# A change to a kernel

A Trainium2 kernel in raw Bass. Each change is traced through the code before it is run; then its result is given, and at the end why.

## The inputs

From the reference program:

~~~python
D_MODEL = 1024
BATCH = 1
SEQ = 512
DEPTH = 1
MIX_WIDTH = D_MODEL
HEAD_DIM = 64
ATT_WIDTH = MIX_WIDTH // 2
ATT_HEADS = ATT_WIDTH // HEAD_DIM
IDX_HEADS = 4
IDX_DIM = HEAD_DIM
TOPK_MAX = 256
Q_BLOCK = 128
ROPE_THETA = 10000.0
INDEXER_SCALE = (IDX_HEADS ** -0.5) * (IDX_DIM ** -0.5)
SSD_WIDTH = MIX_WIDTH - ATT_WIDTH
SSD_HEAD_DIM = 64
SSD_HEADS = SSD_WIDTH // SSD_HEAD_DIM
SSD_GROUPS = 2
D_STATE = 64
CONV_WIDTH = 4
CONV_CH = SSD_WIDTH + 2 * SSD_GROUPS * D_STATE
CHUNK = 128
N_GROUPS_MOE = 4
EXPERTS_PER_GROUP = 4
N_EXPERTS = N_GROUPS_MOE * EXPERTS_PER_GROUP
TOP_K_IN_GROUP = 2
EXPERT_FF = 256
ALPHA = (2 * DEPTH) ** 0.25
BETA = (8 * DEPTH) ** -0.25
LN_EPS = 1e-5
IN_SPLIT_SIZES = (ATT_WIDTH, HEAD_DIM, HEAD_DIM, IDX_HEADS * IDX_DIM, IDX_DIM, IDX_HEADS, SSD_WIDTH, CONV_CH, SSD_HEADS)
IN_WIDTH = sum(IN_SPLIT_SIZES)
IN_SPLIT_POINTS = tuple(int(v) for v in np.cumsum(IN_SPLIT_SIZES)[:-1])
DEPTH_2 = 2
MEM_LEN = 256
RNN_WIDTH = D_MODEL
def setup_inputs(seed=0):
    out = dict(first_inputs(seed))
    for name, value in second_inputs(seed + 1).items():
        if name != "x":
            out[name + "_2"] = value
    return out
def setup_inputs(seed=0):
    import zlib
    import numpy as np
    out = dict(_drawn_inputs(seed))
    spreads = {}
    factors = {'conv_b': 5.777,
     'b_route_group': 18.599,
     'b_route_expert': 8.0,
     'conv_b_2': 6.6,
     'b_rg_2': 200.0,
     'b_ig_2': 64.0,
     'sinks_2': 24.508}
    for name, (base, spread) in spreads.items():
        noise = np.random.default_rng([zlib.crc32(name.encode()), seed]).standard_normal(out[name].shape)
        drawn = base * np.exp(spread * noise) if base else spread * noise
        out[name] = jnp.asarray(drawn.astype(out[name].dtype))
    for name, factor in factors.items():
        out[name] = (out[name] * factor).astype(out[name].dtype)
    return out
~~~

## The kernel

This version passes the check below. Parts that the changes do not touch are left out, as marked.

~~~python
from contextlib import ExitStack
import numpy as np
import concourse.bass as bass
from concourse import mybir
ALU = mybir.AluOpType
ACT = mybir.ActivationFunctionType
F32 = mybir.dt.float32
F32R = mybir.dt.float32r
I32 = mybir.dt.int32
AX = mybir.AxisListType
P = 128
T = 512
NT = T // P
D = 1024
KD = D // P
# ... lines 16 to 25 left out
LAYERS, MEM = 2, 256
ALPHA2 = 4 ** 0.25
Q_HEADS2, KV_HEADS2, X_HEADS = 16, 2, 4
# ... lines 29 to 35 stand in the diff
L_BASE = N_FIRST
SLABS = L_BASE + LAYERS * N_LAYER
# ... lines 38 to 41 left out
ROW = D + PER_GROUP
# ... lines 43 to 51 left out
PHASE_SEMS = (
# ... lines 53 to 58 left out
    "hi_ready", "lo_ready",
    "chunk_ready",
    "small_products", "turned",
    "scores", "scores_read", "maxima",
    "probs",
# ... lines 64 to 71 stand in the diff
    "sp_in", "sp_exp", "sp_sum", "sp_log", "sp_done",
    "cumulated", "decay_in", "decays", "tokens_x",
# ... lines 74 to 121 left out
def build(nc, A, out):
# ... lines 123 to 133 left out
    w_hi = place("w_hi", [P, RING, SLAB], F32R)
    w_lo = place("w_lo", [P, RING, SLAB], F32R)
    rows = place("rows", [P, NT, ROW])
    res = rows[:, :, 0:D]
    x_at = top[0]
    x_hi = place("x_hi", [P, KD, T], F32R)
    x_lo = place("x_lo", [P, KD, T], F32R)
    const_at = top[0]
    const = place("const", [P, NCONST])
    gain = place("gain", [P, 2, D])
# ... lines 144 to 149 left out
    stats = place("stats", [P, NT, 2, 6])
# ... lines 151 to 153 left out
    shift = place("shift", [P, NT])
# ... lines 155 to 172 left out
    slots = place("slots", [P, 8])
# ... lines 174 to 180 left out
    for name, width in CONSTS:
# ... lines 182 to 184 left out
    ps = nc.alloc_psum_tensor("ps", [P, 8, 512], F32)
# ... lines 186 to 209 left out
    oh1 = place("oh1", [P, KD, T], F32R, 0)
    ol1 = place("ol1", [P, KD, T], F32R, 16)
# ... lines 212 to 297 left out
    with ExitStack() as ctx:
        def sem(name):
            return ctx.enter_context(nc.semaphore(name))
        s = {name: sem(name) for name in PHASE_SEMS}
# ... lines 302 to 304 left out
        raw_landed = [sem(f"raw_landed{i}") for i in range(RING)]
        hi_done, lo_done, slab_used = sem("hi_done"), sem("lo_done"), sem("slab_used")
# ... lines 307 to 313 stand in the diff
        mem_landed, mem_turned, mem_copied = sem("mem_landed"), sem("mem_turned"), sem("mem_copied")
        kv_landed = [sem(f"kv_landed{i}") for i in range(KV_LANDINGS)]
        kv_half, kv_full, kv_out = sem("kv_half"), sem("kv_full"), sem("kv_out")
        kv_stored = [sem(f"kv_stored{i}") for i in range(4)]
        block_landed = [sem("block_landed0"), sem("block_landed1")]
# ... lines 319 to 326 left out
        def f_pair(v, c0, width=256):
            for h in range(2):
                yield v[:, 4 * h:4 * h + 4, c0:c0 + width]
        def rows_of(v, ks_, c0=0):
# ... lines 331 to 378 left out
        def _(sync):
            slab = Count()
            def load(src):
                slot = slab.n % RING
# ... lines 383 to 416 left out
            def load_up(u, half):
                ks_ = slice(4 * half, 4 * half + 4)
# ... lines 419 to 459 left out
            for l in range(LAYERS):
# ... lines 461 to 469 stand in the diff
                pool.wait_ge(hi_done, value)
                pool.tensor_tensor(w_lo[:, slot, :], w_raw[:, slot, :], w_hi[:, slot, :].bitcast(F32),
                                   ALU.subtract).then_inc(lo_done, 1)
            pool.wait_ge(blanked, 1)
            for b in range(BLOCKS):
                pool.dma_start(xs[b * P:b * P + P, :], gain[:, :, :].rearrange("p a n -> p (a n)")[:, 0:ROW])\
                    .then_inc(cleared, 16)
            for n in range(N_FIRST):
                low(n % RING, n + 1)
# ... lines 479 to 483 left out
            for t in range(NT):
                pool.indirect_dma_start(ysum[:, t, :], None, ys, bass.IndirectOffsetOnAxis(slot_no[:, t:t + 1], 0))\
# ... lines 486 to 491 stand in the diff
            used_later = [False]
            def mm(o, a, b, first=True, last=True, inc=None):
                ins = pe.matmul(o, a, b, start=first, stop=last)
                if inc is not None:
                    assert not used_later[0]
                    ins.then_inc(s[inc], 1)
                elif used_later[0]:
                    ins.then_inc(slab_used, 1)
                    used_later[0] = False
                return ins
            def flip(o, a, inc=None):
                n = a.shape[0]
                ins = pe.transpose(o, a, ident[:n, :n])
                if inc is not None:
                    assert not used_later[0]
                    ins.then_inc(s[inc], 1)
                elif used_later[0]:
                    ins.then_inc(slab_used, 1)
                    used_later[0] = False
            def flush():
                if used_later[0]:
                    pe.drain().then_inc(slab_used, 1)
                    used_later[0] = False
            def barrier():
                flush()
                pe.drain().then_inc(arrived, 1)
                pe.wait_ge(go[phase.n % 2], 1)
                pe.drain()
                phase.n += 1
            def take():
                pe.wait_ge(lo_done, slab.at(1))
                slab.n += 1
                return (slab.n - 1) % RING
            def three(o, ah, al, bh, bl, first, last, inc=None):
                mm(o, ah, bh, first, False)
                mm(o, al, bh, False, False)
                return mm(o, ah, bl, False, last, inc)
            def three_t(o, xh, xl, wh, wl, first, last, inc=None):
                mm(o, xh, wh, first, False)
                mm(o, xh, wl, False, False)
                return mm(o, xl, wh, False, last, inc)
            def pair_f(banks, xh, xl, width=256, nt=T, inc="products", follow=False, base=0):
                if follow:
                    order = ((0, 0), (0, 1), (1, 0), (1, 1), (0, 2), (1, 2), (0, 3), (1, 3))
                else:
                    order = tuple((c, kk) for c in range(2) for kk in range(4))
                for h in range(2):
                    slot = take()
                    for c, kk in order:
                        m = (P, width - P)[c]
                        k, col, end = 4 * h + kk, kk * width + c * P, kk == 3
                        if follow and c == 0:
                            pe.wait_ge(s["lo_ready"], base + k + 1)
                        ins = three(ps[:m, banks[c], 0:nt], w_hi[:, slot, col:col + m], w_lo[:, slot, col:col + m],
                                    xh[:, k, 0:nt], xl[:, k, 0:nt], k == 0, k == 7,
                                    inc if (h == 1 and end) else None)
# ... lines 548 to 575 stand in the diff
                    col = k * width
                    if follow:
                        pe.wait_ge(s["lo_ready"], k + 1)
                    three(ps[:, bank, :], w_hi[:, slot, col:col + P], w_lo[:, slot, col:col + P], x_hi[:, k, :],
                          x_lo[:, k, :], k == 0, k == KD - 1, "narrow_products" if k == KD - 1 else None)
                used_later[0] = True
            def narrow_to_tokens(bank, width):
# ... lines 583 to 586 left out
            def kv(f):
                u, half = f // 2, f % 2
# ... lines 589 to 599 left out
                ins.then_inc(kv_full if half else kv_half, 1)
# ... lines 601 to 608 left out
            def to_features(src, tiles=NT, second=None):
                for k in range(KD):
                    if second is not None and k == KD // 2:
                        pe.wait_ge(second, 16)
                    for t in range(tiles):
# ... lines 614 to 626 stand in the diff
                    if u > last:
                        return
# ... lines 629 to 631 left out
                def transposes(u):
                    n = width(units[u]) // P
# ... lines 634 to 697 left out
            for j in range(4):
                slot = take()
                for t in range(NT):
                    for kk in range(2):
                        k, tk, wk = 2 * j + kk, slice(t * P, t * P + P), slice(kk * 512, kk * 512 + 512)
# ... lines 703 to 721 left out
            attention(UNITS1, width1, sc1, pt1, scores1, lambda unit, h, j: vt1[:, j, :], by_head=True,
                      beside=lambda: kv(3), before_values=lambda: pe.wait_ge(kv_out, 2))
# ... lines 724 to 743 left out
            for c in range(NT):
# ... lines 745 to 763 left out
                for g in range(S_GROUPS):
                    pe.wait_ge(s["decayed"], 2 * c + g + 1)
                    for h in range(4):
                        q = (g * 4 + h) * HD
                        mm(ps[:, 4, q:q + HD], lm[:, g, h, :], xdt[:, c, q:q + HD],
                           inc="chunk_products" if (h == 3 and g == 1) else None)
# ... lines 770 to 838 left out
            def down(u):
# ... lines 840 to 844 left out
                for k in range(2):
                    fk = slice(k * P, k * P + P)
                    for half in range(2):
                        wk = slice(k * SLAB + 512 * half, k * SLAB + 512 * half + 512)
# ... lines 849 to 878 left out
            pe.sem_inc(s["products"], NT)
# ... lines 880 to 883 left out
            kv(31)
# ... lines 885 to 891 stand in the diff
                    smalls[0] += 1
# ... lines 893 to 895 left out
                def turn(source, evacuated):
                    bank = small_bank()
                    pe.wait_ge(s["evacuated"], evacuated)
                    mm(bank, consts["rot2"], source, inc="small_products")
# ... lines 900 to 920 left out
                def scores2(u, unit):
                    i, p = unit
                    lo, w = max(i - 1, 0) * P, width2(unit)
# ... lines 924 to 926 left out
                last = len(UNITS2) - 1
# ... lines 928 to 971 left out
                for g in range(2):
                    for h in range(2):
                        slot = take()
                        for q in range(4):
# ... lines 976 to 978 left out
                            for kk in range(2):
                                k, col = 4 * h + 2 * blk + kk, (2 * blk + kk) * 256 + c * P
# ... lines 981 to 1018 left out
                pe.wait_ge(s["lo_ready"], KD)
# ... lines 1020 to 1022 left out
                for half, (c0, n) in enumerate(FF_HALVES):
                    for p in range(n // 2):
# ... lines 1025 to 1030 left out
                        if half and p < 2:
                            pe.wait_ge(s["first_half_summed"], 2 * p + 2)
                        elif p >= 2:
                            pe.wait_ge(s["hidden"], 2 * (pairs - 1))
                        pair_f((b + 2, b + 3), x_hi, x_lo, inc="ups_full")
                        pairs += 1
                    flush()
                    pe.wait_ge(s["hidden_lo"], 2 * pairs)
# ... lines 1039 to 1045 stand in the diff
            slab, phase = Count(), Count()
            links = [0]
            def link(ins):
                links[0] += 1
                ins.then_inc(s["act_link"], 1)
                act.wait_ge(s["act_link"], links[0])
            def barrier():
                act.drain().then_inc(arrived, 1)
                act.wait_ge(go[phase.n % 2], 1)
                act.drain()
                phase.n += 1
                links[0] = 0
            def split(count):
                for _ in range(count):
                    n = slab.n
                    act.wait_ge(raw_landed[n % RING], 16 * (n // RING + 1))
                    if n >= RING:
                        act.wait_ge(slab_used, slab.at(1 - RING))
                    act.activation(w_hi[:, n % RING, :], w_raw[:, n % RING, :], ACT.Copy).then_inc(hi_done, 1)
                    slab.n += 1
# ... lines 1066 to 1068 left out
            def high_parts(hi, nt=T, affine=None, base=0):
                for k in range(KD):
                    act.wait_ge(s["transposed"], base + k + 1)
                    if affine is None:
# ... lines 1073 to 1080 stand in the diff
                    act.wait_ge(s["maxima"], u + 1)
                    if u >= 4:
                        act.wait_ge(s["values_read"], u - 3)
                    for h in range(2):
                        act.activation(sc[:, u % 2, h, 0:w], sc[:, u % 2, h, 0:w], ACT.Exp,
                                       bias=nmax[:, u % 4, h:h + 1], accum_out=den[:, u % 4, h:h + 1])\
# ... lines 1087 to 1106 left out
            def softplus(e, x, log, u):
                act.wait_ge(s["sp_in"], 1)
                act.activation(e, x, ACT.Exp, scale=-1.0).then_inc(s["sp_exp"], 1)
                act.wait_ge(s["sp_sum"], 1)
                act.activation(log, u, ACT.Ln).then_inc(s["sp_log"], 1)
            def kv_store(u):
# ... lines 1113 to 1117 left out
                act.activation(kv_staged(u)[:, :], ps[:, KV_BANK[u], :], ACT.Copy).then_inc(kv_out, 1)
                act.wait_ge(kv_out, u + 1)
                act.dma_start(kvs[u // 8, u % 8], kv_staged(u)[:, :]).then_inc(kv_stored[u % 4], 16)
            def per_feature(name, l):
                return A[name + "_f"][l]
# ... lines 1123 to 1139 stand in the diff
            act.dma_start(const[:, 0:P], A["tables"][:, 0:P]).then_inc(first_landed, 16)
            x = A["x"][0].rearrange("(t p) d -> p t d", p=P)
            for h in range(2):
                act.dma_start(res[:, :, 512 * h:512 * h + 512], x[:, :, 512 * h:512 * h + 512]).then_inc(x_landed[h], 16)
            act.dma_start(const[:, P:NCONST], A["tables"][:, P:NCONST]).then_inc(start, 16)
            high_parts(x_hi)
            split(RING)
            act.wait_ge(start, 16)
            barrier()
            for j in range(8):
                m = 68 if j == 7 else P
                act.wait_ge(s["products"], j + 1)
                act.activation(pf[:m, j, :], ps[:m, j, :], ACT.Copy).then_inc(s["evacuated"], 1)
# ... lines 1153 to 1155 left out
            act.wait_ge(s["products"], 11)
            tv = ps[:, 2, :].rearrange("p (t n) -> p t n", t=NT)
            act.activation(vt1[:, :, :], tv[:, :, HD:2 * HD], ACT.Copy)
            act.wait_ge(s["products"], 12)
# ... lines 1160 to 1200 left out
            for c in range(6):
                act.activation(xc1[:, c, :], pf[:, 8 + c, :], ACT.Identity, scale=taps[:, 3, c:c + 1],
                               bias=tap_bias[:, c:c + 1]).then_inc(s["taps0"], 1)
# ... lines 1204 to 1224 left out
            for j in range(2 * NT):
# ... lines 1226 to 1228 left out
                for h in range(4):
                    col = (j // 2) * 8 + (j % 2) * 4 + h
# ... lines 1231 to 1246 left out
            for k in range(KD):
                act.wait_ge(s["transposed"], k + 1)
                act.activation(xt[:, k, :], ps[:, k, :], ACT.Identity, scale=gain_f[:, 0, k:k + 1],
                               bias=gain_f[:, 1, k:k + 1]).then_inc(s["hi_ready"], 1)
# ... lines 1251 to 1282 left out
            act.activation(xblk[:, 0, D:ROW], ps[:, 7, 0:PER_GROUP], ACT.Copy).then_inc(s["first_gates_copied"], 1)
            for step in range(1, UNITS + 1):
# ... lines 1285 to 1297 left out
                act.activation(eh[:, u % 2, :], ps[:, 4, 0:256], ACT.Copy).then_inc(s["hidden_h"], 1)
# ... lines 1299 to 1304 left out
            assert slab.n == L_BASE, slab.n
            load_norm("ln2_g", "ln2_b", 0)
            act.wait_ge(s["params_landed"], 16 * 10)
            barrier()
            kv_store(13)
# ... lines 1310 to 1317 stand in the diff
                     (gate_bias[:, 1, :], per_feature("b_ig_2", l)),
                     (lam[:, 0, :], per_feature("lru_lambda_2", l)),
# ... lines 1320 to 1323 left out
                for j in range(10):
                    act.wait_ge(s["products"], NT + j + 1)
                    dst = qf[:, j - 2, :] if j >= 2 else (kr[:, :] if j == 0 else vr[:, :])
                    act.activation(dst, ps[:, (j % 6), :], ACT.Copy).then_inc(s["evacuated"], 1)
                    if j % 2:
                        split(2)
                for x in range(len(UNITS2) + 4):
                    if x < len(UNITS2):
                        w = width2(UNITS2[x])
                        act.wait_ge(s["maxima"], x + 1)
                        for h in range(2):
                            act.activation(sc2[:, x % 4, h, 0:w + 1], sc2[:, x % 4, h, 0:w + 1], ACT.Exp,
                                           bias=nmax[:, x % 4, h:h + 1], accum_out=den[:, x % 4, h:h + 1])\
                               .then_inc(s["probs"], 1)
                    u = x - 1
                    if 0 <= u < len(UNITS2):
                        w = width2(UNITS2[u])
                        act.wait_ge(s["sums_inverted"], u + 1)
                        act.activation(sc2[:, u % 4, 1, 0:w], sc2[:, u % 4, 1, 0:w], ACT.Copy,
                                       scale=rden[:, u % 4, 1:2]).then_inc(s["divided_too"], 1)
# ... lines 1344 to 1371 left out
                for j in range(8):
# ... lines 1373 to 1376 left out
                    act.activation(xc2[:, j, :], t4[:, j % 4, :], ACT.Identity, scale=taps[:, 3, j:j + 1],
                                   bias=tap_bias[:, j:j + 1]).then_inc(s["taps0"], 1)
# ... lines 1379 to 1411 left out
                for p in range(4):
                    for j in (2 * p, 2 * p + 1):
                        act.wait_ge(s["products"], 24 + j + 1)
# ... lines 1415 to 1417 left out
                for j in range(8):
                    act.wait_ge(s["chunk_ready"], j + 1)
                    act.activation(yh[:, j, :], xc2[:, j, :], ACT.Copy).then_inc(s["hi_ready"], 1)
# ... lines 1421 to 1423 left out
                for p in range(4):
                    gates_of(p, 4 * p - 4 if p >= 2 else None)
                    split(2)
                    for j in (2 * p, 2 * p + 1):
                        act.wait_ge(s["chunk_ready"], j + 1)
                        act.activation(mh[:, j, :], mg[:, j, :], ACT.Copy).then_inc(s["hi_ready"], 1)
                    if p >= 2:
                        split(2)
# ... lines 1432 to 1440 stand in the diff
                load((kc[:, :, :].rearrange("p (u c) n -> p u (c n)", c=2), kvs[l, 0:4].rearrange("u p n -> p u n")),
                     *((vc[:, t, :].rearrange("p (u n) -> p u n", u=4),
                        kvs[l, 4:8].rearrange("u p (t n) -> t p u n", t=2)[t]) for t in range(2)))
                for j in range(8):
                    act.wait_ge(s["products"], NT + j + 1)
                    act.activation(qc[:, j, :], ps[:, j, :], ACT.Copy).then_inc(s["evacuated"], 1)
                    if j % 2:
                        split(2)
                act.wait_ge(s["params_landed"], 16 * 4 + 16 * 3)
                barrier()
                attention(UNITS3, width3, sc3, pt3)
# ... lines 1452 to 1460 stand in the diff
                    for p in range(n // 2):
# ... lines 1462 to 1469 left out
                        for c in range(2):
                            act.wait_ge(s["hidden"], 2 * pairs + c + 1)
                            act.activation(fh[:, 2 * p + c, :], fhd[:, c, :], ACT.Copy).then_inc(s["hidden_hi"], 1)
                        split(2)
                        pairs += 1
                    if half == 0:
                        load_norm("ln3_g_2", "ln3_b_2", l)
# ... lines 1477 to 1485 stand in the diff
            links = [0]
            def link(ins):
                links[0] += 1
                ins.then_inc(s["dve_link"], 1)
                dve.wait_ge(s["dve_link"], links[0])
            def barrier():
                dve.wait_ge(arrived, 2)
                dve.drain()
                dve.sem_clear(phase_range)
                dve.sem_clear(arrived)
                dve.sem_clear(go[1 - phase.n % 2])
# ... lines 1497 to 1505 stand in the diff
                return lambda k: ps[:, k, 0:nt]
# ... lines 1507 to 1510 left out
            def attention(units, width, sc, mask_of, scale, out_of, by_head=False):
                def front(u):
# ... lines 1513 to 1519 left out
                    if mask is None:
                        dve.tensor_scalar(dst, src, scale, None, ALU.mult).then_inc(s["scores_read"], 1)
# ... lines 1522 to 1542 left out
            def softplus_end(x, e, u, log, tmp, to):
# ... lines 1544 to 1547 left out
                link(dve.tensor_tensor(tmp, e, tmp, ALU.subtract))
                link(dve.reciprocal(to, u))
                link(dve.tensor_tensor(tmp, tmp, to, ALU.mult))
                dve.wait_ge(s["sp_log"], 1)
# ... lines 1552 to 1569 stand in the diff
                def second(t):
# ... lines 1571 to 1579 stand in the diff
                first(0)
                for t in range(1, NT):
                    first(t)
                    second(t - 1)
                second(NT - 1)
            def residual_gain(scale=None):
                for t in range(NT):
                    ins = dve.tensor_tensor(res[:, t, :], res[:, t, :], gain[:, 0, :], ALU.mult)
                link(ins)
                for t in range(NT):
                    ins = dve.tensor_tensor(res[:, t, :], res[:, t, :], gain[:, 1, :], ALU.add)
                link(ins)
                if scale is not None:
                    link(dve.tensor_scalar(res[:, :, :], res[:, :, :], scale, None, ALU.mult))
            dve.memset(gain[:, :, :], 0.0).then_inc(blanked, 1)
# ... lines 1595 to 1600 left out
            for j, c in enumerate((0, 1, 2, 3, 5, 6)):
                dve.wait_ge(s["products"], j + 1)
# ... lines 1603 to 1606 left out
            for c, plain, turned, ready in ((4, 6, 7, 11), (7, 0, 1, 12)):
                dve.wait_ge(s["products"], ready)
# ... lines 1609 to 1689 left out
            for c in range(NT):
# ... lines 1691 to 1714 left out
                link(dve.tensor_tensor(ot1[:, c, 512:D], yt[:, :], zt[:, c, :], ALU.mult))
                link(dve.scalar_tensor_tensor(sq[:, :], ot1[:, c, 512:D], 1.0, ot1[:, c, 512:D], ALU.mult, ALU.mult,
                                              accum_out=mv[:, c, 0:1]))
            dve.tensor_scalar(mv[:, :, 0], mv[:, :, 0], 1.0 / 512, EPS, ALU.mult, ALU.add).then_inc(s["variance"], 1)
            dve.wait_ge(s["deviation"], 1)
            link(dve.reciprocal(rdev[:, :], dev[:, :]))
# ... lines 1721 to 1727 stand in the diff
            dve.wait_ge(s["hi_ready"], 1)
            for t in range(NT):
                ins = dve.tensor_tensor(res[:, t, :], res[:, t, :], gain[:, 0, :], ALU.mult)
            link(ins)
            for t in range(NT):
                ins = dve.tensor_tensor(res[:, t, :], res[:, t, :], gain[:, 1, :], ALU.add)
# ... lines 1734 to 1749 left out
            dve.tensor_tensor(g_exp, g_log, one4(g_max, 4), ALU.subtract).then_inc(s["gate_in"], 1)
# ... lines 1751 to 1817 left out
            dve.tensor_tensor(rows[:, :, D:ROW], hot1, hot2, ALU.add).then_inc(s["slots_ready"], 1)
# ... lines 1819 to 1842 left out
            def add_experts(t):
                dve.wait_ge(gathered, 16 * NT)
                dve.scalar_tensor_tensor(res[:, t, :], res[:, t, :], ALPHA1, ysum[:, t, :], ALU.mult, ALU.add)\
# ... lines 1846 to 1852 stand in the diff
                softplus_end(lam[:, 0, :], lam[:, 2, :], lam[:, 3, :], lam[:, 4, :], lam[:, 5, :], lam[:, 6, :])
# ... lines 1854 to 1947 left out
                def low(j):
                    dve.wait_ge(s["hi_ready"], 8 + j + 1)
# ... lines 1950 to 1961 left out
                for p in range(4):
                    b = 4 * (p % 2)
                    for c in range(2):
                        j = 2 * p + c
                        dve.wait_ge(s["evacuated"], j + 1)
                        dve.wait_ge(s["products"], (4 * p - 2 if p >= 2 else 2 * p) + c + 1)
# ... lines 1968 to 1971 left out
                    for j in (2 * p, 2 * p + 1):
                        dve.wait_ge(s["hi_ready"], j + 1)
# ... lines 1974 to 1987 stand in the diff
                    for p in range(n // 2):
# ... lines 1989 to 1998 left out
                        for c in range(2):
                            j, chunk = 2 * pairs + c, 2 * p + c
                            dve.wait_ge(s["hidden_hi"], j + 1)
                            dve.tensor_tensor(fl[:, chunk, :], fhd[:, c, :], fh[:, chunk, :].bitcast(F32), ALU.subtract)\
                               .then_inc(s["hidden_lo"], 1)
                        pairs += 1
                    if half == 0:
                        for t in range(NT):
                            dve.wait_ge(s["products"], NT + t + 1)
                            y = res[:, t, :].rearrange("p (a b) -> p a b", a=2)
# ... lines 2009 to 2018 stand in the diff
          "cq_w_2", "ckv_w_2", "co_w_2", "ln2_g_2", "ln2_b_2", "ffn_wi_2", "ffn_wo_2", "ln3_g_2", "ln3_b_2"]
# ... lines 2020 to 2041 left out
~~~

## The check

Each version is built for the chip and then run in the instruction-level simulator with its race detector on. The run must end, and the outputs must be finite and agree with the reference within bounds. A version can fail by a data race, a semaphore race, a deadlock, NaN or inf, wrong values, a read of memory that it has not written, or a refusal by the build. The simulator fills memory that was never written with NaN and refuses most reads of bytes that still belong to an earlier tile. The race detector takes semaphore waits and drains, with what follows from them, as order. Queue order serves between TensorE's matmuls and transposes, except in the row-tile case below; on another engine it does not order a compute instruction's write after an earlier compute instruction's read, whatever the distance. It also counts as data races, when nothing orders them, two engines on one PSUM bank and 32-partition quadrant, reads included; two matmuls from different row tiles of one tiling mode into one bank and quadrant; and two Pool instructions in which different Q7 cores both read or both write the same 16 partitions, the cores being counted from each operand's start partition. A wait on an engine's compute instruction covers its earlier compute instructions. Most reads of SBUF or PSUM bytes last written under another tensor's name are refused, padding included.

## Change 1, to the kernel above

~~~diff
--- before.py
+++ after.py
@@ -29,7 +29,7 @@
 FF2 = 2816
 XR0, GR0, QQ0, KK0, VV0, GRNN0, GATT0 = 0, 1024, 2048, 3072, 3200, 3328, 4352
 SLAB, RING = 1024, 3
-TAIL = 2
+TAIL = 3
 N_IN, N_FIRST = 19, 27
 N_LAYER = 152
 FF_HALVES = ((0, 12), (12, 10))
@@ -64,8 +64,8 @@
     "sums_inverted", "divided", "divided_too",
     "probs_t", "probs_t_copied",
     "values", "values_read",
-    "summed", "variance", "shift_ready",
-    "deviation", "normalised",
+    "last_half", "half_summed", "summed", "variance", "shift_ready",
+    "deviation", "normalised", "last_normalised", "affine_done",
     "relu", "relu_used",
     "narrow_products", "narrow_copied",
     "taps0", "convolved", "activated",
@@ -307,7 +307,7 @@
         arrived, stored, start = sem("arrived"), sem("stored"), sem("start")
         first_landed, x_landed = sem("first_landed"), [sem("x_landed0"), sem("x_landed1")]
         go = [sem("go_even"), sem("go_odd")]
-        finished = sem("finished")
+        out_normalised, out_scaled, out_ready = sem("out_normalised"), sem("out_scaled"), [sem(f"out_ready{t}") for t in range(NT)]
         blanked, cleared, scattered, block_stored, gathered = sem("blanked"), sem("cleared"), sem("scattered"), sem("block_stored"), sem("gathered")
         pair_landed = [sem(f"pair_landed{i}") for i in range(RAWS)]
         pair_hi, pair_lo, pair_used = sem("pair_hi"), sem("pair_lo"), sem("pair_used")
@@ -461,9 +461,10 @@
                 for src in layer_slabs(l):
                     load(src)
             assert slab.n == SLABS, slab.n
-            sync.wait_ge(finished, 1)
-            sync.dma_start(out[0].rearrange("(t p) d -> p t d", p=P), res).then_inc(stored, 16)
-            sync.wait_ge(stored, 16)
+            for t in range(NT):
+                sync.wait_ge(out_ready[t], 1)
+                sync.dma_start(out[0, t * P:t * P + P, :], res[:, t, :]).then_inc(stored, 16)
+            sync.wait_ge(stored, 16 * NT)
         @block.gpsimd
         def _(pool):
             def low(slot, value):
@@ -486,6 +487,11 @@
                     .then_inc(gathered, 16)
             for n in range(N_FIRST, SLABS):
                 low(n % RING, n + 1)
+            for t in (0, 1):
+                pool.wait_ge(out_normalised, t + 1)
+                pool.tensor_tensor(res[:, t, :], res[:, t, :], gain[:, 0, :], ALU.mult).then_inc(out_scaled, 1)
+                pool.wait_ge(out_scaled, t + 1)
+                pool.tensor_tensor(res[:, t, :], res[:, t, :], gain[:, 1, :], ALU.add).then_inc(out_ready[t], 1)
         @block.tensor
         def _(pe):
             slab, phase = Count(), Count()
@@ -548,28 +554,38 @@
                         if h == 0 and (c, kk) == order[-1]:
                             ins.then_inc(slab_used, 1)
                 used_later[0] = True
-            def rows_t(xh, xl, n, tiles=NT, norm=True):
-                def part(t, half, k, slot):
+            def rows_t(xh, xl, n, norm=True):
+                def part(t, k, slot, half):
                     tk, wk = slice(t * P, t * P + P), slice(512 * half, 512 * half + 512)
+                    inc = None
+                    if k == n - 1:
+                        inc = "products" if half else "last_half" if (norm and t == NT - 1) else None
                     return three_t(ps[:, 2 * t + half, :], xh[:, k, tk], xl[:, k, tk], w_hi[:, slot, wk],
-                                   w_lo[:, slot, wk], k == 0, k == n - 1,
-                                   "products" if (k == n - 1 and half == 1) else None)
-                single = n - TAIL if norm else n
+                                   w_lo[:, slot, wk], k == 0, k == n - 1, inc)
+                def both(t, k, slot):
+                    part(t, k, slot, 0)
+                    return part(t, k, slot, 1)
+                single = n - TAIL
                 for k in range(single):
                     slot = take()
-                    for t in range(tiles):
-                        for half in range(2):
-                            ins = part(t, half, k, slot)
-                    if k < n - 1:
-                        ins.then_inc(slab_used, 1)
-                used_later[0] = not norm
-                if norm:
-                    slots = [take() for _ in range(TAIL)]
-                    for t in range(tiles):
-                        for half in range(2):
-                            for i, slot in enumerate(slots):
-                                part(t, half, single + i, slot)
-                    pe.drain().then_inc(slab_used, TAIL)
+                    for t in range(NT):
+                        ins = both(t, k, slot)
+                    ins.then_inc(slab_used, 1)
+                a, b = take(), take()
+                for t in (0, 1):
+                    both(t, single, a)
+                    both(t, single + 1, b)
+                c = take()
+                for t in (0, 1):
+                    both(t, single + 2, c)
+                for t in (2, 3):
+                    ins = both(t, single, a)
+                ins.then_inc(slab_used, 1)
+                for t in (2, 3):
+                    for half in range(2):
+                        part(t, single + 1, b, half)
+                        part(t, single + 2, c, half)
+                pe.drain().then_inc(slab_used, TAIL - 1)
             def narrow(bank, width, follow=False):
                 slot = take()
                 for k in range(KD):
@@ -614,13 +630,20 @@
                         flip(ps[:, k, t * P:t * P + P], src[:, t, k * P:k * P + P],
                              "transposed" if t == tiles - 1 else None)
             def normed_to_features(banks_in_use=True):
+                def turn_tile(t, ks_, inc=None):
+                    for k in ks_:
+                        flip(ps[:, k, t * P:t * P + P], res[:, t, k * P:k * P + P], inc)
+                if banks_in_use:
+                    pe.wait_ge(s["summed"], NT - 1)
+                for t in range(NT - 1):
+                    pe.wait_ge(s["normalised"], t + 1)
+                    turn_tile(t, range(2 * (NT - 1)))
                 if banks_in_use:
                     pe.wait_ge(s["summed"], NT)
-                for t in range(NT):
-                    pe.wait_ge(s["normalised"], t + 1)
-                    for k in range(KD):
-                        flip(ps[:, k, t * P:t * P + P], res[:, t, k * P:k * P + P],
-                             "transposed" if t == NT - 1 else None)
+                for t in range(NT - 1):
+                    turn_tile(t, range(2 * (NT - 1), KD))
+                pe.wait_ge(s["last_normalised"], 1)
+                turn_tile(NT - 1, range(KD), "transposed")
             def attention(units, width, sc, pt, scores_of, values_of, by_head=False, beside=None, before_values=None):
                 last = len(units) - 1
                 def scores(u):
@@ -885,7 +908,7 @@
             pe.wait_ge(kv_out, 16)
             for l in range(LAYERS):
                 n0, b0 = slab.n, phase.n
-                normed_to_features(banks_in_use=False)
+                normed_to_features(banks_in_use=l > 0)
                 smalls = [0]
                 def small_bank():
                     n = smalls[0]
@@ -1039,7 +1062,6 @@
                     if half:
                         barrier()
                     rows_t(fh, fl, n, norm=half == 1)
-                pe.wait_ge(s["summed"], NT)
                 assert (slab.n - n0, phase.n - b0) == (N_LAYER, LAYER_BARRIERS), (slab.n - n0, phase.n - b0)
         @block.scalar
         def _(act):
@@ -1073,8 +1095,9 @@
                         act.activation(hi[:, k, 0:nt], ps[:, k, 0:nt], ACT.Copy).then_inc(s["hi_ready"], 1)
                         continue
                     g, b = affine(k)
-                    link(act.activation(ps[:, k, 0:nt], ps[:, k, 0:nt], ACT.Identity, scale=g, bias=b))
-                    act.activation(hi[:, k, 0:nt], ps[:, k, 0:nt], ACT.Copy).then_inc(s["hi_ready"], 1)
+                    act.activation(hi[:, k, 0:nt], ps[:, k, 0:nt], ACT.Identity, scale=g, bias=b).then_inc(s["hi_ready"], 1)
+                    act.activation(ps[:, k, 0:nt], ps[:, k, 0:nt], ACT.Identity, scale=g, bias=b)\
+                       .then_inc(s["affine_done"], 1)
             def attention(units, width, sc, pt, by_head=False, beside=None):
                 def exps(u):
                     w = width(units[u])
@@ -1123,17 +1146,17 @@
             def load_norm(g, b, l):
                 load((gain[:, 0, :], A[g][l].partition_broadcast(P)), (gain[:, 1, :], A[b][l].partition_broadcast(P)),
                      (gain_f[:, 0, :], per_feature(g, l)), (gain_f[:, 1, :], per_feature(b, l)))
-            def normalise_tiles(beside=None):
+            def normalise_tiles(beside=None, last=False):
                 def normalise(t):
                     act.wait_ge(s["shift_ready"], t + 1)
                     act.activation(res[:, t, :], res[:, t, :], ACT.Identity, scale=rdev[:, t:t + 1],
-                                   bias=shift[:, t:t + 1]).then_inc(s["normalised"], 1)
+                                   bias=shift[:, t:t + 1]).then_inc(out_normalised if last else s["normalised"], 1)
                 for t in range(NT):
                     act.wait_ge(s["variance"], t + 1)
                     act.activation(dev[:, t:t + 1], mv[:, t, 1:2], ACT.Sqrt).then_inc(s["deviation"], 1)
                     if t:
                         normalise(t - 1)
-                    if t == 1 and beside is not None:
+                    elif beside is not None:
                         beside()
             def norm_high_parts(base=0):
                 high_parts(x_hi, affine=lambda k: (gain_f[:, 0, k:k + 1], gain_f[:, 1, k:k + 1]), base=base)
@@ -1310,8 +1333,8 @@
             kv_store(14)
             normalise_tiles(beside=lambda: kv_store(15))
             for l in range(LAYERS):
-                end = slab.n + N_LAYER
-                split(RING)
+                end = L_BASE + (l + 1) * N_LAYER
+                split(RING if l == 0 else RING - 1)
                 load((taps[:, :, :], per_feature("conv_w_2", l)),
                      (tap_bias[:, :], per_feature("conv_b_2", l)),
                      (gate_bias[:, 0, :], per_feature("b_rg_2", l)),
@@ -1432,9 +1455,9 @@
                 barrier()
                 load_norm("ln1_g_2", "ln1_b_2", l)
                 split(KD - TAIL)
-                normalise_tiles()
+                normalise_tiles(beside=lambda: split(1))
                 act.wait_ge(s["params_landed"], 16 * 4)
-                split(TAIL)
+                split(TAIL - 1)
                 norm_high_parts()
                 for i in range(4):
                     act.wait_ge(kv_stored[i], 4 * KV_UNITS)
@@ -1452,9 +1475,9 @@
                 load_norm("ln2_g_2", "ln2_b_2", l)
                 high_parts(oh3)
                 split(KD - TAIL)
-                normalise_tiles()
+                normalise_tiles(beside=lambda: split(1))
                 act.wait_ge(s["params_landed"], 16 * 4)
-                split(TAIL)
+                split(TAIL - 1)
                 norm_high_parts(base=KD)
                 pairs = 0
                 for half, (c0, n) in enumerate(FF_HALVES):
@@ -1477,9 +1500,9 @@
                         split(n)
                 act.wait_ge(s["params_landed"], 16 * 8)
                 barrier()
-                split(FF_HALVES[1][1] - RING)
-                normalise_tiles()
+                split(FF_HALVES[1][1] - TAIL)
                 assert slab.n == end
+                normalise_tiles(beside=(lambda: split(1)) if l < LAYERS - 1 else None, last=l == LAYERS - 1)
         @block.vector
         def _(dve):
             phase = Count()
@@ -1497,9 +1520,11 @@
                 dve.drain().then_inc(go[phase.n % 2], 1)
                 phase.n += 1
                 links[0] = 0
-            def low_parts(hi, lo, source, nt=T, base=0):
+            def low_parts(hi, lo, source, nt=T, base=0, affine=False):
                 for k in range(KD):
                     dve.wait_ge(s["hi_ready"], base + k + 1)
+                    if affine:
+                        dve.wait_ge(s["affine_done"], k + 1)
                     dve.tensor_tensor(lo[:, k, 0:nt], source(k), hi[:, k, 0:nt].bitcast(F32), ALU.subtract)\
                        .then_inc(s["lo_ready"], 1)
             def from_banks(nt=T):
@@ -1552,18 +1577,28 @@
                 link(dve.tensor_tensor(tmp, tmp, log, ALU.add))
                 link(dve.tensor_scalar(to, x, 0.0, None, ALU.max))
                 link(dve.tensor_tensor(to, to, tmp, ALU.add))
-            def layer_norm(alpha, in_banks=True, add=None):
+            def layer_norm(alpha, in_banks=True, add=None, last=False):
                 def first(t):
-                    if in_banks:
+                    if in_banks and t == NT - 1:
+                        y = res[:, t, 0:512]
+                        dve.wait_ge(s["last_half"], 1)
+                        dve.scalar_tensor_tensor(y, y, alpha, ps[:, 2 * t, :], ALU.mult, ALU.add).then_inc(s["half_summed"], 1)
+                        dve.wait_ge(s["half_summed"], 1)
+                        dve.bn_stats(stats[:, t, 0, :], y)
+                        y = res[:, t, 512:D]
                         dve.wait_ge(s["products"], t + 1)
-                        y = res[:, t, :].rearrange("p (a b) -> p a b", a=2)
-                        dve.scalar_tensor_tensor(y, y, alpha, ps[:, 2 * t:2 * t + 2, :], ALU.mult, ALU.add)\
-                           .then_inc(s["summed"], 1)
+                        dve.scalar_tensor_tensor(y, y, alpha, ps[:, 2 * t + 1, :], ALU.mult, ALU.add).then_inc(s["summed"], 1)
                         dve.wait_ge(s["summed"], t + 1)
-                    elif add is not None:
-                        add(t)
+                    else:
+                        if in_banks:
+                            dve.wait_ge(s["products"], t + 1)
+                            y = res[:, t, :].rearrange("p (a b) -> p a b", a=2)
+                            dve.scalar_tensor_tensor(y, y, alpha, ps[:, 2 * t:2 * t + 2, :], ALU.mult, ALU.add)\
+                               .then_inc(s["summed"], 1)
+                        else:
+                            add(t)
                         dve.wait_ge(s["summed"], t + 1)
-                    dve.bn_stats(stats[:, t, 0, :], res[:, t, 0:512])
+                        dve.bn_stats(stats[:, t, 0, :], res[:, t, 0:512])
                     link(dve.bn_stats(stats[:, t, 1, :], res[:, t, 512:D]))
                     link(dve.bn_aggr(mv[:, t, :], stats[:, t, :, :]))
                     dve.tensor_scalar(mv[:, t, 1:2], mv[:, t, 1:2], EPS, None, ALU.add).then_inc(s["variance"], 1)
@@ -1571,9 +1606,8 @@
                     dve.wait_ge(s["deviation"], t + 1)
                     link(dve.reciprocal(rdev[:, t:t + 1], dev[:, t:t + 1]))
                     if t == NT - 1:
-                        dve.wait_ge(s["normalised"], t)
                         dve.tensor_scalar(res[:, t, :], res[:, t, :], mv[:, t, 0:1], rdev[:, t:t + 1],
-                                          ALU.subtract, ALU.mult).then_inc(s["normalised"], 1)
+                                          ALU.subtract, ALU.mult).then_inc(out_normalised if last else s["last_normalised"], 1)
                         return
                     dve.scalar_tensor_tensor(shift[:, t:t + 1], mv[:, t, 0:1], -1.0, rdev[:, t:t + 1], ALU.mult,
                                              ALU.mult).then_inc(s["shift_ready"], 1)
@@ -1721,7 +1755,7 @@
             for c in range(NT):
                 dve.tensor_scalar(ot1[:, c, 512:D], ot1[:, c, 512:D], rdev[:, c:c + 1], None, ALU.mult)
             barrier()
-            low_parts(oh1, ol1, from_banks())
+            low_parts(oh1, ol1, from_banks(), affine=True)
             barrier()
             layer_norm(ALPHA1)
             dve.wait_ge(s["transposed"], KD)
@@ -1846,7 +1880,7 @@
                    .then_inc(s["summed"], 1)
             layer_norm(1.0, in_banks=False, add=add_experts)
             for l in range(LAYERS):
-                low_parts(x_hi, x_lo, from_banks())
+                low_parts(x_hi, x_lo, from_banks(), affine=True)
                 dve.wait_ge(s["params_landed"], 16 * 6)
                 link(dve.tensor_scalar(lam[:, 0, :], lam[:, 0, :], -1.0, None, ALU.mult))
                 softplus_start(lam[:, 0, :], lam[:, 1, :])
@@ -1974,14 +2008,14 @@
                         dve.tensor_tensor(ml[:, j, :], mg[:, j, :], mh[:, j, :].bitcast(F32), ALU.subtract)
                 barrier()
                 layer_norm(ALPHA2)
-                low_parts(x_hi, x_lo, from_banks())
+                low_parts(x_hi, x_lo, from_banks(), affine=True)
                 residual_gain()
                 barrier()
                 attention(UNITS3, width3, sc3, lambda unit: None, 256 ** -0.5,
                           lambda unit: heads(ot3[:, unit[0], 512 * unit[1]:512 * unit[1] + 512], 2))
                 low_parts(oh3, ol3, from_banks())
                 layer_norm(ALPHA2)
-                low_parts(x_hi, x_lo, from_banks(), base=KD)
+                low_parts(x_hi, x_lo, from_banks(), base=KD, affine=True)
                 residual_gain()
                 pairs = 0
                 for half, (c0, n) in enumerate(FF_HALVES):
@@ -2009,10 +2043,11 @@
                             dve.scalar_tensor_tensor(y, y, ALPHA2, ps[:, 2 * t:2 * t + 2, :], ALU.mult, ALU.add)\
                                .then_inc(s["first_half_summed"], 1)
                 barrier()
-                layer_norm(1.0)
-            dve.wait_ge(s["normalised"], NT)
-            residual_gain()
-            dve.drain().then_inc(finished, 1)
+                layer_norm(1.0, last=l == LAYERS - 1)
+            dve.wait_ge(out_normalised, NT)
+            for t in (2, 3):
+                link(dve.tensor_tensor(res[:, t, :], res[:, t, :], gain[:, 0, :], ALU.mult))
+                dve.tensor_tensor(res[:, t, :], res[:, t, :], gain[:, 1, :], ALU.add).then_inc(out_ready[t], 1)
 _PLAIN = ["x", "w_in", "dt_bias", "a_log", "d_skip", "w_out", "ln1_g", "ln1_b",
           "w_gate", "w_up", "w_down", "ln2_g", "ln2_b", "mem_2", "w_in_2", "w_rg_2",
           "w_ig_2", "w_br_rnn_2", "w_br_attn_2", "sinks_2", "w_out_2", "ln1_g_2", "ln1_b_2",
~~~

### Trace

1. Hunks in order.
- `TAIL` 2→3. Semaphores `last_half`, `half_summed`, `last_normalised`, `affine_done` join `PHASE_SEMS`.
- `finished` gives way to `out_normalised`, `out_scaled` and four `out_ready`.
- The sync engine stores per tile of `res`. Pool scales tiles 0 and 1 with `gain`.
- `rows_t`: the last three slabs `a, b, c`, banks 0–7, `slab_used` counts.
- `normed_to_features`: banks 0–5 first, 6–7 later, tile 3 last. Layer 1 now has `banks_in_use`; the wait on `summed` at the layer's end goes.
- `high_parts`, affine branch: `hi` written straight from `ps`, then `ps` rewritten in place.
- `normalise_tiles`: `last`, and `beside` at t = 0. `split` counts moved.
- `low_parts`: `affine` wait. `layer_norm`: tile 3 in two halves; one `normalised` wait removed.
- DVE scales tiles 2 and 3 at the end.

2. Slab accounting, n = 8. `single = 5`, so slabs 0–4 each give one `slab_used`. Then `a, b = take(), take()` and `c = take()` hold slabs 5, 6, 7, three slots in a ring of 3. The increment on the last `a` part is the sixth, and the drain adds 2, total 8. ACT has three slabs ahead at the phase start and runs `split(KD - TAIL)` = 5, the last of which needs the fifth release: it comes from k = 4. The later `split(1)` needs the release of `a`, and `split(TAIL - 1)` the drain's two. PE waits for nothing meanwhile except `lo_done`, which Pool raises after ACT's split, on slabs whose split needs only releases that PE has already given. No cycle.

3. Does the count survive the layer change? The second FFN half has n = 10 and `split(10 - TAIL)` = 7, after which `assert slab.n == end` holds with `end = L_BASE + (l + 1) * N_LAYER`. At l = 0 one more slab goes in `beside`, and layer 1 begins with `split(RING - 1)` = 2: three altogether. At l = 1 `beside` is None. The totals agree.

4. Split tile 3. PE raises `last_half` after ps bank 6 at k = n-1. DVE reads bank 6 while PE writes bank 7, different banks, so no collision. DVE waits on `half_summed` before `bn_stats` of columns 0:512, then on `products` 4 and `summed` 4 for the rest. The first FFN half has `norm=False`, so `last_half` is not raised there. Closed.

5. Does PE overwrite banks still in use? It waits `summed` 3, by which tiles 0–2 have left banks 0–5, and writes k 0–5 there. Banks 6–7 wait for `summed` 4. Tile 3 comes after `last_normalised`, and only then is `transposed` raised. For k = 0 every column of bank 0 is then written. At layer 1 the wait that stood at the layer's end is taken over by `banks_in_use=l > 0`.

6. The affine branch of `high_parts`. With k = 0:
`act.activation(hi[:, k, 0:nt], ps[:, k, 0:nt], ACT.Identity, scale=g, bias=b).then_inc(s["hi_ready"], 1)`
reads 512 fp32 words per partition of bank 0. The next instruction on ACT is
`act.activation(ps[:, k, 0:nt], ps[:, k, 0:nt], ACT.Identity, scale=g, bias=b)`,
which writes those same words. Is the second's write ordered after the first's read? ACT waits on neither `hi_ready` nor `affine_done` between the two; there is no drain and no `link`. The only ACT wait in the loop, `s["transposed"]` at `base + k + 1`, comes before the first of them and is raised by PE.

7. Can queue order serve? The check says that outside TensorE queue order does not order a write after an earlier read, whatever the distance. The Trainium skill's PSUM page calls the ScalarE queue strict FIFO, yet that concerns issue order, and no printed wait on ACT between the two names the first instruction's completion. The before version had the in-place write first and used `link(...)`, a completion wait, before the Copy read; the removed `link` is exactly such an ordering. The same pair repeats at k = 3 (bank 3) and k = 7 (bank 7). So the read of the first and the write of the second are an unordered pair on bank k.

8. Is the branch reached? `norm_high_parts` passes an `affine` lambda and is called in printed lines after `normalise_tiles` in both layers. `low_parts(oh1, ol1, from_banks(), affine=True)` also awaits `affine_done`; its ACT counterpart stands in left-out lines, and the only printed increment of `affine_done` is in this branch. So the pair likely occurs already in the first block, and certainly in the layer loop.

9. Consumers. DVE waits `hi_ready` k+1 and `affine_done` k+1 before subtracting `hi` from the rewritten bank, so that engine pair is ordered, and ACT and DVE do not meet in the bank. In the phase with `base=KD`, `high_parts(oh3)` raises no `affine_done`, so waiting for k+1 without base is right. Both activations compute the same value, so the numbers would be sound.

10. `out_normalised` has two raisers, ACT for tiles 0–2 and DVE for tile 3. Could DVE's increment meet Pool's wait for 1 or 2? DVE's tile 3 waits `deviation` 4, raised by ACT's fourth Sqrt, which follows `normalise(0)` and `normalise(1)`; that wait covers them. So both are already counted. DVE's own wait is for all 4. Pool separates its multiply and add by `out_scaled`, and both operands are in SBUF. The four stores each follow their own `out_ready`. On DVE, `link` stands between the multiply and the add of each tile. These close.

11. Weighing. Slab counts, tile-3 halves, bank reuse and output hand-over hold on the printed lines; the total number of semaphores cannot be formed from them. The fault is the pair in `high_parts`: an ACT read of `ps[:, k, 0:nt]` followed by an ACT write of the same words with no completion wait. It does not depend on the schedule, and nothing found earlier stops the run. The forecast is that the race detector reports a data race on a PSUM bank between two ScalarE activations.

Verdict before the run: it fails with a data race (chance of passing: 7 in 100).

### Result

The version passed the check. It also gave the right result on a Trainium2 chip.

## Why change 1 passed

A near version failed with a data race:

~~~text
PsumBankConflict: PSUM bank conflict (core 0): PE WRITE(ps) and the earlier Activation WRITE(ps) both use PSUM bank 0, partitions 0-31, and nothing orders them: the earlier instruction is Activation instruction #456 and engine PE is only synchronized with Activation instructions through #455.
Prior Instruction I-15828 : ACT Activation out=[dt.float32@ps_set:[[4096, 128], [1, 512]]] in=[dt.float32@ps_set:[[4096, 128], [1, 512]], dt.float32@gain_f_57_set+8:[[16, 128], [1, 1]], dt.float32@gain_f_57_set:[[16, 128], [1, 1]], 0] func=ActivationFunctionType.Identity  update:S[affine_done]++1
[cut]
~~~

From that version to this one:

~~~diff
--- before.py
+++ after.py
@@ -538,29 +538,20 @@
                 return mm(o, xl, wh, False, last, inc)
             def pair_f(banks, xh, xl, width=256, nt=T, inc="products", follow=False, base=0):
-                def follow_slab(h, slot):
-                    for k in range(4 * h, 4 * h + 4):
-                        cols = [slice((k % 4) * width + c * P, (k % 4) * width + c * P + P) for c in range(2)]
-                        pe.wait_ge(s["hi_ready"], base + k + 1)
-                        for c in range(2):
-                            mm(ps[:, banks[c], 0:nt], w_hi[:, slot, cols[c]], xh[:, k, 0:nt], k == 0, False)
-                            mm(ps[:, banks[c], 0:nt], w_lo[:, slot, cols[c]], xh[:, k, 0:nt], False, False)
-                        pe.wait_ge(s["lo_ready"], base + k + 1)
-                        for c in range(2):
-                            ins = mm(ps[:, banks[c], 0:nt], w_hi[:, slot, cols[c]], xl[:, k, 0:nt], False, k == 7,
-                                     inc if k == 7 else None)
-                    return ins
-                def slab_in_turn(h, slot):
-                    for c in range(2):
-                        for kk in range(4):
-                            m = (P, width - P)[c]
-                            k, col, end = 4 * h + kk, kk * width + c * P, kk == 3
-                            ins = three(ps[:m, banks[c], 0:nt], w_hi[:, slot, col:col + m], w_lo[:, slot, col:col + m],
-                                        xh[:, k, 0:nt], xl[:, k, 0:nt], k == 0, k == 7,
-                                        inc if (h == 1 and end) else None)
-                    return ins
+                if follow:
+                    order = ((0, 0), (0, 1), (1, 0), (1, 1), (0, 2), (1, 2), (0, 3), (1, 3))
+                else:
+                    order = tuple((c, kk) for c in range(2) for kk in range(4))
                 for h in range(2):
-                    ins = (follow_slab if follow else slab_in_turn)(h, take())
-                    if h == 0:
-                        ins.then_inc(slab_used, 1)
+                    slot = take()
+                    for c, kk in order:
+                        m = (P, width - P)[c]
+                        k, col, end = 4 * h + kk, kk * width + c * P, kk == 3
+                        if follow and c == 0:
+                            pe.wait_ge(s["lo_ready"], base + k + 1)
+                        ins = three(ps[:m, banks[c], 0:nt], w_hi[:, slot, col:col + m], w_lo[:, slot, col:col + m],
+                                    xh[:, k, 0:nt], xl[:, k, 0:nt], k == 0, k == 7,
+                                    inc if (h == 1 and end) else None)
+                        if h == 0 and (c, kk) == order[-1]:
+                            ins.then_inc(slab_used, 1)
                 used_later[0] = True
             def rows_t(xh, xl, n, norm=True):
~~~

The delicate place is bank reuse after the new affine order. `hi_ready` now fires on the first activation, while bank k is still to be rewritten by the second, which raises `affine_done`. So `hi_ready` no longer shows that ACT is done with the bank.

What keeps it right is a chain. DVE waits `dve.wait_ge(s["affine_done"], k + 1)` before the subtraction that raises `lo_ready`, and PE waits `pe.wait_ge(s["lo_ready"], base + k + 1)` before its products. That orders PE after both ACT's rewrite and DVE's read. For k 0 and 1 the `follow` order does c = 0 first, so the second bank is opened only after two `lo_ready`.

The near version waited on `hi_ready` before its first `mm` calls. Its message says PE is synchronized only through #455, while #456, updating `affine_done`, writes bank 0; #455 is likely the `hi_ready` activation. PE's write there was not ordered after the rewrite. The rule, one bank for one engine at a time, is in the check and the PSUM page; the gap is in the message.

ACT's own read-then-rewrite of bank k was accepted in simulation, and the chip gave the right result. The printed check rule taken literally says otherwise; nothing printed explains the acceptance. The Trainium skill calls ScalarE strict FIFO and reports stale data for read-after-write, not for this order.

The trace in hindsight. Steps 7 and 11 went wrong; step 6 asks the question and states facts that hold. The two took `act.activation(hi[:, k, 0:nt], ps[:, k, 0:nt], ...)` followed by the in-place activation as a certain race, and step 11 made it independent of the schedule. Step 7 also read the removed `link` as the ordering now missing. That `link` guarded a write followed by a read of the rewritten bank; the new code reads the original bank first, so this read-after-write no longer exists. The sentence on queue order does read as forbidding the new pair, so the forecast followed the printed words, yet the run accepted it.

Step 9 looked only at DVE as consumer and never visited PE's next products in bank 0, the place the near version broke. `if follow and c == 0:` with its `lo_ready` wait, together with DVE's `affine_done` wait, closes that for a first product bank 0, the one that the message names; the calls that pass `follow`, with their banks, are left out. The slab recount (5, 1 and 2 splits; 8 releases), the split tile 3 and the `out_normalised` steps stand.

To carry over. When a ready signal is moved ahead of an in-place PSUM rewrite, check every other engine that next reads or writes that bank, and confirm that its wait covers the rewrite itself and not only the instruction before it.
